# A change to a kernel

A Trainium2 kernel in raw Bass. Each change is traced through the code before it is run; then its result is given, and at the end why.

## The inputs

From the reference program:

~~~python
D_MODEL = 1024
BATCH = 1
SEQ = 512
DEPTH = 2
DEC_BATCH = 1
DEC_SEQ = 32
PAST_LEN = 512
CHUNK = 64
QBLK = 128
EPS = 1e-6
MLA_HEADS = 8
NOPE_DIM = 64
ROPE_DIM = 32
V_DIM = 64
Q_LORA = 384
KV_LORA = 256
ROPE_THETA = 10000.0
MLA_SCALE = (NOPE_DIM + ROPE_DIM) ** -0.5
DSA_HEADS = 8
DSA_KV_HEADS = 2
DSA_GROUP = DSA_HEADS // DSA_KV_HEADS
DSA_HEAD_DIM = 64
DSA_SCALE = DSA_HEAD_DIM ** -0.5
IDX_HEADS = 8
IDX_DIM = 64
IDX_W_SCALE = (IDX_HEADS ** -0.5) * (IDX_DIM ** -0.5)
TOPK_MAX = 256
NUM_BUCKETS = 32
MAX_DISTANCE = 128
W_A = MLA_HEADS * V_DIM
W_B = DSA_HEADS * DSA_HEAD_DIM
SPLIT_SIZES = (Q_LORA, KV_LORA, ROPE_DIM, W_A,
               W_B, DSA_KV_HEADS * DSA_HEAD_DIM, DSA_KV_HEADS * DSA_HEAD_DIM,
               IDX_HEADS * IDX_DIM, IDX_DIM, IDX_HEADS, W_B,
               D_MODEL, D_MODEL)
IN_WIDTH = sum(SPLIT_SIZES)
kernel_name = "hybrid_mla_dsa_streaming_step"
_drawn_inputs = setup_inputs
def setup_inputs(seed: int = 0) -> dict:
    key = jax.random.key(seed)
    ks = jax.random.split(key, 24)
    nrm = jax.random.normal
    f32 = jnp.float32
    H = MLA_HEADS
    return {
        "x_prompt": nrm(ks[0], (BATCH, SEQ, D_MODEL), f32),
        "x_sample": nrm(ks[1], (DEC_BATCH, DEC_SEQ, D_MODEL), f32),
        "c_prompt": nrm(ks[2], (BATCH, D_MODEL), f32),
        "c_sample": nrm(ks[3], (DEC_BATCH, D_MODEL), f32),
        "cache_ckv": nrm(ks[4], (DEPTH, DEC_BATCH, PAST_LEN, KV_LORA), f32),
        "cache_krope": nrm(ks[5], (DEPTH, DEC_BATCH, PAST_LEN, ROPE_DIM), f32),
        "cache_kb": nrm(ks[6], (DEPTH, DEC_BATCH, PAST_LEN, DSA_KV_HEADS, DSA_HEAD_DIM), f32),
        "cache_vb": nrm(ks[7], (DEPTH, DEC_BATCH, PAST_LEN, DSA_KV_HEADS, DSA_HEAD_DIM), f32),
        "cache_kidx": nrm(ks[8], (DEPTH, DEC_BATCH, PAST_LEN, IDX_DIM), f32),
        "w_ada": nrm(ks[9], (DEPTH, D_MODEL, 3 * D_MODEL), f32) * (0.5 * D_MODEL ** -0.5),
        "b_ada": nrm(ks[10], (DEPTH, 3 * D_MODEL), f32) * 0.01,
        "g_norm": 1.0 + 0.02 * nrm(ks[11], (DEPTH, D_MODEL), f32),
        "w_in": nrm(ks[12], (DEPTH, D_MODEL, IN_WIDTH), f32) * D_MODEL ** -0.5,
        "g_qnorm": 1.0 + 0.02 * nrm(ks[13], (DEPTH, Q_LORA), f32),
        "w_uq": nrm(ks[14], (DEPTH, Q_LORA, H * (NOPE_DIM + ROPE_DIM)), f32) * Q_LORA ** -0.5,
        "g_kvnorm": 1.0 + 0.02 * nrm(ks[15], (DEPTH, KV_LORA), f32),
        "w_ukv": nrm(ks[16], (DEPTH, KV_LORA, H * (NOPE_DIM + V_DIM)), f32) * KV_LORA ** -0.5,
        "w_oa": nrm(ks[17], (DEPTH, W_A, D_MODEL), f32) * W_A ** -0.5,
        "w_ob": nrm(ks[18], (DEPTH, W_B, D_MODEL), f32) * W_B ** -0.5,
        "w_out": nrm(ks[19], (DEPTH, D_MODEL, D_MODEL), f32) * D_MODEL ** -0.5,
        "rel_bias": nrm(ks[20], (NUM_BUCKETS, DSA_HEADS), f32) * 0.5,
        "g_final": 1.0 + 0.02 * nrm(ks[21], (D_MODEL,), f32),
    }
def setup_inputs(seed=0):
    import zlib
    import numpy as np
    out = dict(_drawn_inputs(seed))
    spreads = {}
    factors = {'cache_ckv': 5.827,
     'cache_krope': 8.0,
     'cache_kb': 3.404,
     'cache_vb': 2.799,
     'cache_kidx': 3.151,
     'b_ada': 4.138,
     'g_norm': 2.914,
     'g_qnorm': 8.0,
     'w_uq': 3.434,
     'g_kvnorm': 2.855,
     'rel_bias': 5.596,
     'g_final': 2.743}
    for name, (base, spread) in spreads.items():
        noise = np.random.default_rng([zlib.crc32(name.encode()), seed]).standard_normal(out[name].shape)
        drawn = base * np.exp(spread * noise) if base else spread * noise
        out[name] = __import__('jax').numpy.asarray(drawn.astype(out[name].dtype))
    for name, factor in factors.items():
        out[name] = (out[name] * factor).astype(out[name].dtype)
    return out
~~~

## The kernel

This version passes the check below. Parts that the changes do not touch are left out, as marked.

~~~python
from contextlib import ExitStack
import numpy as np
import concourse.bass as bass
from concourse import mybir
from concourse.alu_op_type import AluOpType as ALU
F32 = mybir.dt.float32
BF16 = mybir.dt.bfloat16
F32R = mybir.dt.float32r
ACT = mybir.ActivationFunctionType
AX = mybir.AxisListType
P = 128
D = 1024
TP, TS = 512, 32
NT = TP + TS
HF = NT // 2
PAST = 512
DEPTH = 2
KD = D // P
NH = 8
NOPE, ROPE, VD = 64, 32, 64
QL, KVL = 384, 256
# ... lines 22 to 25 left out
DSA_SCALE = float(HD ** -0.5)
IDX_SCALE = float((NH ** -0.5) * (HD ** -0.5))
TOPK_P, TOPK_S = TP // 4, (PAST + TS) // 4
CHUNK = 64
MASKED = 1e30
UNSEEN = -3.0e38
TAKEN = -3.4e38
CUT = -3.2e38
NQ = TP // P
DOFF, ND = 543, 672
EARLY_GB = 2
FIRST_DSA = 2 + NH * NQ
ADA_STEP = 6
RING = 3
SLOT = 1024
SPLIT = ("kx", "qi", "vb", "ga", "ckv", "cq", "gb", "qb", "kb", "ma", "mb", "wx")
# ... lines 42 to 52 left out
    for tile, before in zip(used[2:] + [("wx", 0), ("wx", 1)], used):
# ... lines 54 to 74 left out
def bank_jobs():
    j = [("kx", 0, b) for b in range(2)] + [("qi", t, b) for t in range(4) for b in range(2)]
    j += [("vb", 0, b) for b in range(2)]
# ... lines 78 to 90 stand in the diff
    s += [("dp", h, i) for h in range(NH) for i in range(NQ)]
    s += [("ds", g, 0) for g in range(2)]
    return s
# ... lines 94 to 98 left out
def half(b):
    return slice(b * HF, (b + 1) * HF)
def build(nc, A):
# ... lines 102 to 105 left out
    job_no = {j: i for i, j in enumerate(jobs)}
    steps = attention_steps()
    NS = len(steps)
    splits = [(k, n) for k, n, _, _ in tiles if k in SPLIT]
# ... lines 110 to 115 left out
    with ExitStack() as ctx:
        def sb(name, shape, dt=F32):
            return ctx.enter_context(nc.sbuf_tensor(name, shape, dt))
        def sem(name):
            return ctx.enter_context(nc.semaphore(name))
# ... lines 121 to 127 left out
        bias_s = sb("bias_s", [P, 2, NT])
        gate_a = sb("gate_a", [P, 4, NT])
        gate_b = sb("gate_b", [P, 4, NT])
        wide = sb("wide", [P, 4352 + 4096 + 2048])
        xT = wide[:, 0:4352].rearrange("p (k t) -> p k t", k=KD)
# ... lines 133 to 151 left out
        ckv = sb("ckv", [P, 2, NT])
        ck_s = sb("ck_s", [P, 2, NT])
        cv_s = sb("cv_s", [P, 5, KVL])
# ... lines 155 to 164 left out
        cq = probs
        pT = sb("pT", [P, 2, 5 * P])
        rstd = [pT[:, n, 0:NT] for n in range(2)]
        logit = sb("logit", [P, 2, NT])
        tmp = logit
        squares = sb("squares", [P, 3, NT])
        unread = squares.rearrange("p a t -> p (a t)")[:, 0:D]
        sel = {i: sb(f"sel{i}", [P, n], BF16) for i, n in ((1, 256), (2, 384), (3, 512), (4, NT))}
# ... lines 173 to 175 left out
        ones = sb("ones", [P, P])
        ident = sb("ident", [P, P])
        swap = sb("swap", [P, P])
# ... lines 179 to 184 left out
        silu_c = sb("silu_c", [P, 2, D])
# ... lines 186 to 190 left out
        mod = sb("mod", [P, 24, 2])
        amp = sb("amp", [P, KD, 2])
        eps = sb("eps", [P, 1])
# ... lines 194 to 198 left out
        ps = ctx.enter_context(nc.psum_tensor("ps", [P, 2, 512], F32))
# ... lines 200 to 202 left out
        def w(kind, n):
            return ring[:, slot_of[kind, n], :]
# ... lines 205 to 208 left out
        x_dram = nc.dram_tensor("x_between", [P, KD, NT], F32, kind="Internal").ap()
# ... lines 210 to 234 left out
        s_prod = sem("ada_products")
        s_sum = sem("ada_sums")
        s_sq = sem("first_squared")
        s_st = sem("first_summed")
        s_rt = sem("first_root")
        s_pre = sem("prelude_vector")
# ... lines 241 to 254 stand in the diff
                             ).then_inc(s_c, 16)
                for dst, src in ((relb[:, :], A["relb"]), (onehot, A["onehot"])):
                    sp.dma_start(dst, src).then_inc(s_bias_in, 16)
                for g in range(8):
# ... lines 259 to 261 left out
                    if g == 1:
                        for dst, src in ((ones[:, :], A["ones"]), (xT, A["xT"])):
                            sp.dma_start(dst, src).then_inc(s_x, 16)
# ... lines 265 to 267 left out
                for dst, src in ((b_ada[:, :], A["b_ada"][DEPTH - 1]), (g_x[:, :], A["g_x"][DEPTH - 1]),
                                 (masks_f, A["masks"]), (repeat_f, A["repeat"]),
                                 (ident[:, :], A["ident"]), (swap[:, :], A["swap"]), (rope_cos[:, :], A["cos"]), (rope_sin[:, :], A["sin"]),
                                 (g_fin[:, :], A["g_fin"])):
                    sp.dma_start(dst, src).then_inc(s_const, 16)
                sp.dma_start(x_dram, A["xT"]).then_inc(s_xout, 16)
                sp.wait_ge(s_bsb, 1)
# ... lines 275 to 280 stand in the diff
                    sp.dma_start(bias_s[TS * r:TS * r + TS, :, :], bass.AP(
                        tensor=scratch.tensor, offset=r * ND + DOFF - PAST - (TS - 1),
                        ap=[[1, TS], [4 * ND, 2], [1, NT]])).then_inc(s_btab, 16)
            @block.tensor
            def _(pe):
# ... lines 286 to 297 left out
            def _(act):
                act.wait_ge(s_c, 16)
                for g in range(2):
                    act.activation(th[:, g, :], silu_c[:, g, :], ACT.Tanh, scale=0.5).then_inc(s_tanh, 1)
# ... lines 302 to 316 stand in the diff
                        act.wait_ge(s_st, k - 2)
                    act.activation(squares[:, k % 3, :], xT[:, k, :], ACT.Square).then_inc(s_sq, 1)
                act.wait_ge(s_st, KD)
# ... lines 320 to 326 stand in the diff
            def _(pool):
# ... lines 328 to 338 stand in the diff
            def _(dve):
                chain = [0]
                def link(ins):
                    chain[0] += 1
                    ins.then_inc(s_pre, 1)
                    dve.wait_ge(s_pre, chain[0])
                link(dve.memset(eps[:, :], EPS))
                for g in range(2):
                    dve.wait_ge(s_tanh, g + 1)
                    dve.scalar_tensor_tensor(out=silu_c[:, g, :], in0=th[:, g, :], scalar=1.0, in1=silu_c[:, g, :],
                                             op0=ALU.add, op1=ALU.mult).then_inc(s_silu, 1)
# ... lines 350 to 371 left out
        s_wlo = sem("weights_lo_ready")
# ... lines 373 to 386 left out
        s_xsq = sem("x_squared")
        s_xsum = sem("x_squares_added")
        s_xst = sem("x_squares_summed")
        s_xrt = sem("x_root_taken")
        s_xin = sem("x_scaled")
        s_full = sem("bank_full")
        s_free = [sem(f"bank_free{b}") for b in range(3)]
# ... lines 394 to 401 left out
        s_sel = sem("selection_ready")
        s_gin = sem("gate_inputs_ready")
        s_gad = sem("gate_product")
        s_gat = sem("gates_ready")
# ... lines 406 to 409 left out
        s_lno = sem("latents_normed")
# ... lines 411 to 414 left out
        s_qrw = sem("rotary_queries_copied")
# ... lines 416 to 430 left out
        s_xup = sem("x_updated")
        s_vch = sem("vector_chain")
        s_ach = sem("scalar_chain")
        s_gch = sem("pool_chain")
        s_out = sem("outputs_stored")
# ... lines 436 to 458 left out
        first_of_use[NS - 2] = 2 + 2 * NH
        used_up = {}
        for n in range(24):
# ... lines 462 to 468 stand in the diff
            used_up[tile] = (s_wlo, i + 1)
# ... lines 470 to 475 stand in the diff
                def _(sp):
                    for dst, src in ((b_ada, A["b_ada"]), (g_x, A["g_x"]), (g_q, A["g_q"]), (g_kv, A["g_kv"])):
                        sp.dma_start(dst[:, :], src[layer]).then_inc(s_par, 16)
                    for n, (kind, t, p, width) in enumerate(tiles):
                        if (kind, t) == ("wx", 5):
                            sp.wait_ge(s_xout, 16)
                            for g in range(2):
                                sp.wait_ge(s_m, 8 * g + 8)
                                sp.dma_start(xT[:, 4 * g:4 * g + 4, :], x_dram[:, 4 * g:4 * g + 4, :]).then_inc(s_xld[g], 16)
# ... lines 485 to 508 left out
                def _(pe):
                    def loaded(kind, n):
                        pe.wait_ge(s_w[slot_of[kind, n]], 16 * load_no[kind, n])
                    def bank(job):
                        i = job_no[job]
                        if i >= 3:
                            pe.wait_ge(s_free[i % 3], i // 3)
                        return pj[i % 3]
# ... lines 517 to 521 left out
                    def project(job):
                        kind, t, b = job
                        pe.wait_ge(s_wlo, split_no[kind, t] + 1)
                        out = bank(job)
                        for k in range(KD):
                            last = three(out[:, 0:HF], (kind, t), k, b)
                        last.then_inc(s_full, 1)
# ... lines 529 to 594 left out
                    wt = w("uk", 0)[:, 0:1024].rearrange("p (c n) -> p c n", c=2)
                    for t in range(4):
# ... lines 597 to 600 left out
                        last.then_inc(s_full, 1)
                    loaded("uv", 0)
                    wt = w("uv", 0)[:, 0:1024].rearrange("p (c n) -> p c n", c=2)
                    for t in range(NQ):
                        out = bank(("uv", t, 0))
                        for c in range(2):
                            last = pe.matmul(out[:, :], ckv[:, c, P * t:P * t + P], wt[:, c, :],
# ... lines 608 to 635 stand in the diff
                    pe.wait_ge(s_qn, 8)
                    for h in range(NH):
                        if h % 4 == 0:
                            loaded("ukt", h // 4)
                        wt = ring[0:64, slot_of["ukt", h // 4], 0:1024].rearrange("p (h c) -> p h c", h=4)
# ... lines 641 to 708 left out
                    def values(s):
# ... lines 710 to 733 left out
                        if s == 1:
                            pe.wait_ge(s_oev, 1)
                            loaded("uvs", 0)
                            wt = w("uvs", 0)[:, 0:1024].rearrange("p (c n) -> p c n", c=2)
# ... lines 738 to 742 left out
                    for s in range(NS + 3):
                        if s < NS:
                            scores(s)
                        if 0 <= s - 2 < NS:
                            turn(s - 2)
                        if s - 3 >= 0:
# ... lines 749 to 754 stand in the diff
                        for b in range(2):
                            for a, (kind, src) in enumerate((("ya", gate_a), ("yb", gate_b))):
                                out = bank((kind, f, b))
                                for k in range(4):
                                    last = pe.matmul(out[:, 0:HF], w8("wo", f)[:, 4 * a + k, :], src[:, k, half(b)],
# ... lines 760 to 772 stand in the diff
                    def link(ins):
                        chain[0] += 1
                        ins.then_inc(s_ach, 1)
                        act.wait_ge(s_ach, chain[0])
                    def full(job):
                        i = job_no[job]
                        act.wait_ge(s_full, i + 1)
                        return pj[i % 3]
                    def free(ins, job):
                        ins.then_inc(s_free[job_no[job] % 3], 1)
# ... lines 783 to 795 left out
                    prepared = [0]
# ... lines 797 to 877 left out
                    act.activation(rstd[0].rearrange("p (b t) -> p b t", b=2), ps[:, :, 0:HF], ACT.Sqrt,
                                   bias=eps[:, :], scale=1.0 / KVL).then_inc(s_lrt, 1)
                    act.wait_ge(s_lst, 5)
                    for b in range(2):
                        last = act.activation(rstd[1][:, half(b)], pt[b][:, 0:HF], ACT.Sqrt,
                                              bias=eps[:, :], scale=1.0 / QL)
# ... lines 884 to 891 left out
                    act.wait_ge(s_out, 16)
                    for t in range(4):
                        src = full(("uk", t, 0))
                        act.activation(k_mla[0:64, 2 * t, :], src[0:64, :], ACT.Copy)
                        act.activation(k_mla[0:64, 2 * t + 1, :], src[64:128, :], ACT.Copy).then_inc(s_kv, 1)
                        act.wait_ge(s_kv, t + 1)
                        act.sem_inc(s_free[job_no["uk", t, 0] % 3], 1)
                    for t in range(NQ):
                        act.activation(v_mla[:, t, :], full(("uv", t, 0))[:, :], ACT.Copy).then_inc(s_kv, 1)
# ... lines 901 to 906 stand in the diff
                            act.activation(q_mla[0:64, 2 * t, half(b)], src[0:64, 0:HF], ACT.Copy)
# ... lines 908 to 919 stand in the diff
                    act.activation(qa_s[:, :, :].rearrange("p c n -> p (c n)"), po[:, :], ACT.Copy).then_inc(s_qac, 1)
                    def exp(s):
                        kind, h, i = steps[s]
# ... lines 923 to 925 left out
                        if kind[0] == "m":
# ... lines 927 to 931 left out
                            scale = 1.0
                        else:
                            src, scale = logit[:, s % 2, 0:n], -1.0
                        act.activation(dst, src, ACT.Exp, bias=negmax[:, s % 4:s % 4 + 1], scale=scale,
                                       accum_out=total[:, s % 4:s % 4 + 1]).then_inc(s_exp, 1)
# ... lines 937 to 953 left out
                    def project_out(job):
# ... lines 955 to 958 left out
                        if kind in ("qb", "kb"):
                            sparse_in[0] += 1
                            if kind == "qb":
                                end = HF if b == 0 else TP - HF
                                dst = reverse(qb[:, t, 0:TP], b * HF, b * HF + end)
                                ins = act.activation(dst, src[:, 0:end], ACT.Copy, scale=-DSA_SCALE)
                                if b:
                                    ins = act.activation(reverse(qb[:, t, TP:NT], 0, TS), src[:, end:HF], ACT.Copy,
                                                         scale=-DSA_SCALE)
# ... lines 968 to 971 left out
                        else:
                            merge_in[0] += 1
                            th = th_a if kind == "ma" else th_b
                            act.activation(th[:, t, half(b)], src, ACT.Tanh, scale=0.5).then_inc(s_mth, 1)
                            act.wait_ge(s_mth, merge_in[0])
                        act.sem_inc(s_free[job_no[job] % 3], 1)
                    for s in range(NS + 2):
# ... lines 979 to 982 left out
                        for job in fill_at.get(s - 1, ()):
                            filler(job)
                    for f in range(8):
# ... lines 986 to 1002 stand in the diff
                    def link(ins):
                        chain[0] += 1
                        ins.then_inc(s_vch, 1)
                        dve.wait_ge(s_vch, chain[0])
                    def full(job):
                        i = job_no[job]
                        dve.wait_ge(s_full, i + 1)
                        return pj[i % 3]
                    def free(ins, job):
                        ins.then_inc(s_free[job_no[job] % 3], 1)
# ... lines 1013 to 1047 left out
                    for n, (i, h) in enumerate(isteps):
# ... lines 1049 to 1052 left out
                        acc = widx[i][0:m, :]
                        weight = wi[0:m, i, h:h + 1]
                        if h == 0:
                            dve.tensor_scalar(acc, src, weight, None, ALU.mult).then_inc(s_iac, 1)
                        else:
                            dve.scalar_tensor_tensor(out=acc, in0=src, scalar=weight, in1=acc,
                                                     op0=ALU.mult, op1=ALU.add).then_inc(s_iac, 1)
# ... lines 1060 to 1074 stand in the diff
                        last = dve.scalar_tensor_tensor(out=ckv[:, c, :], in0=ckv[:, c, :], scalar=g_kv[:, c:c + 1],
                                                        in1=rstd[0], op0=ALU.mult, op1=ALU.mult)
                    last.then_inc(s_lno, 1)
                    link(dve.reciprocal(rstd[1], rstd[1]))
                    for c in range(3):
# ... lines 1080 to 1086 stand in the diff
                            job = ("uqs", r, b)
                            dve.wait_ge(s_qrw, 2 * r + b + 1)
                            dve.tensor_tensor(rope1[:, :], pT[:, r, half(b)], rope_cos[:, half(b)], ALU.mult)
                            link(dve.tensor_tensor(rope2[:, :], full(job)[:, 0:HF], rope_sin[:, half(b)], ALU.mult))
                            dve.sem_inc(s_free[job_no[job] % 3], 1)
                            for j in range(4):
                                rows = slice(32 * j, 32 * j + 32)
                                last = dve.tensor_tensor(q_mla[64:96, 4 * r + j, half(b)], rope1[rows, :], rope2[rows, :],
# ... lines 1095 to 1100 stand in the diff
                        n = P * (i + 1)
                        mx = negmax[:, s % 4:s % 4 + 1]
                        if kind == "ms":
                            ins = dve.tensor_reduce(mx, ps[:, :, 0:HF], AX.XY, ALU.max, negate=True)
                        elif kind == "mp":
                            ins = dve.tensor_reduce(mx, ps[:, s % 2, 0:n], AX.X, ALU.max, negate=True)
                        elif kind == "dp":
                            if h == 0 and i == 0:
                                dve.wait_ge(s_btab, 80)
                                dve.wait_ge(s_gat, 16)
# ... lines 1111 to 1159 left out
                    def adaptive(n, g):
                        if g == 0:
                            dve.wait_ge(s_w[slot_of["ada", n]], 16 * load_no["ada", n])
                        dve.tensor_tensor_reduce(unread, w("ada", n)[:, 0:D], silu_c[:, g, :],
                                                 1.0, 0.0, ALU.mult, ALU.add, mod[:, n, g:g + 1]).then_inc(s_ada, 1)
                        dve.wait_ge(s_ada, 2 * n + g + 1)
                    for s in range(NS + 4):
                        if s - 4 in ends:
                            outputs(s - 4)
                        if s - 4 == 1:
                            sample_outputs()
                        if s < NS:
# ... lines 1172 to 1177 stand in the diff
                    for g in range(2):
                        last = dve.scalar_tensor_tensor(out=mod[:, 16:24, g], in0=mod[:, 16:24, g], scalar=0.5,
                                                        in1=b_ada[:, 16:24], op0=ALU.mult, op1=ALU.add)
                    link(last)
                    link(dve.tensor_scalar(mod[:, 16:24, :], mod[:, 16:24, :], 0.5, None, ALU.mult))
                    dve.wait_ge(s_mth, 32)
                    for f in range(8):
                        for b in range(2):
# ... lines 1186 to 1190 left out
                            dve.sem_inc(s_free[job_no[jb] % 3], 1)
                            dve.wait_ge(s_free[job_no[ja] % 3], job_no[ja] // 3 + 1)
                            if f:
                                dve.wait_ge(s_mlo, 2 * f + b - 1)
# ... lines 1195 to 1226 stand in the diff
                    split = [0]
                    def rest(count=1):
                        for _ in range(count):
                            n = split[0]
                            split[0] += 1
                            pool.wait_ge(s_whi, n + 1)
# ... lines 1233 to 1240 stand in the diff
                    rest(2)
                    pool.wait_ge(s_wlo, 3)
                    pool.wait_ge(s_cache, 16 * 7)
# ... lines 1244 to 1246 left out
                    pool.tensor_copy(kr_s[64:96, TP:NT], kr[64:96, TP:NT]).then_inc(s_kxc, 1)
# ... lines 1248 to 1250 left out
                    def gate(gt, t, b):
# ... lines 1252 to 1254 left out
                        th, v = tmp[:, k % 2, 0:HF], tmp[:, k % 2, HF:NT]
                        pool.tensor_tensor(th, th, v, ALU.mult).then_inc(s_gad, 1)
                        pool.wait_ge(s_gad, k + 1)
                        pool.tensor_tensor(gt[:, t, half(b)], th, v, ALU.add).then_inc(s_gat, 1)
                    for t in range(4):
                        for b in range(2):
                            gate(gate_a, t, b)
                        rest()
                    rest(5)
                    for t in range(EARLY_GB):
# ... lines 1265 to 1278 stand in the diff
                            gate(gate_b, t, b)
                        rest()
                    rest(5)
                    pool.wait_ge(s_qkb, 10)
                    pool.tensor_copy(kb_s[:, TP:NT], kb[:, TP:NT]).then_inc(s_gch, 1)
                    pool.tensor_copy(qb_s[:, :].rearrange("p (a q) -> p a q", a=4), qb[:, :, TP:NT]).then_inc(s_gch, 1)
# ... lines 1285 to 1294 left out
        with nc.Block() as block:
            @block.vector
            def _(dve):
# ... lines 1298 to 1301 left out
            def _(sp):
# ... lines 1303 to 1312 left out
def _constants():
# ... lines 1314 to 1322 left out
    return {
# ... lines 1324 to 1326 left out
        "repeat": np.tile(np.eye(TS)[::-1], (1, 4)).astype(np.float32),
        "cos": np.tile(np.concatenate([cos, cos]), (4, 1)).astype(np.float32),
        "sin": np.tile(np.concatenate([-sin, sin]), (4, 1)).astype(np.float32),
# ... lines 1330 to 1334 left out
def _weights(l, w_ada, w_in, w_uq, w_ukv, w_oa, w_ob, w_out):
# ... lines 1336 to 1339 left out
    uk = ukv[:, :, 0:NOPE].reshape(KVL, NH * NOPE)
    uv = ukv[:, :, NOPE:].reshape(KVL, NH * VD)
    ob = w_ob[l].reshape(2, 4, 64, D).transpose(1, 0, 2, 3).reshape(4 * P, D)
    whole = {"uk": _tile(uk, slice(None)), "uv": _tile(uv, slice(None)), "uvs": _tile(uv, slice(None)),
             "vb": _tile(w_in[l], O_VB + r(P)),
             "kb": _tile(w_in[l], O_KB + r(P))}
    spans = {"qi": O_QI, "ga": O_GA, "ckv": O_CKV, "cq": O_CQ, "ma": O_MA, "mb": O_MB}
    parts = []
    for kind, t, p, width in stored_tiles():
        if kind == "ada":
            a = w_ada[(l + 1) % DEPTH if t < 16 else l][:, span(0, t)].T
        elif kind in whole:
            a = whole[kind]
        elif kind == "kx":
            a = np.concatenate([_tile(w_in[(l + 1) % DEPTH], np.concatenate([O_KI + r(64), O_KR + r(32), O_WI + r(NH)])),
                                np.zeros((P, KD, 24), np.float32)], axis=2)
        elif kind in spans:
            a = _tile(w_in[l], span(spans[kind], t))
# ... lines 1358 to 1365 stand in the diff
        elif kind == "ukt":
            a = ukv[:, 4 * t:4 * t + 4, 0:NOPE].transpose(2, 1, 0)
        elif kind == "wo":
            a = np.concatenate([_tile(w_oa[l], span(0, t)), _tile(ob, span(0, t))], axis=1)
# ... lines 1370 to 1374 left out
def kernel(x_prompt, x_sample, c_prompt, c_sample, cache_ckv, cache_krope, cache_kb, cache_vb, cache_kidx,
# ... lines 1376 to 1380 left out
        np.asarray(a) for a in (x_prompt, x_sample, c_prompt, c_sample, cache_ckv, cache_krope, cache_kb, cache_vb,
                                cache_kidx, w_ada, b_ada, g_norm, w_in, g_qnorm, w_uq, g_kvnorm, w_ukv, w_oa, w_ob,
                                w_out, rel_bias, g_final))
# ... lines 1384 to 1388 left out
    ins.update(
        xT=x.T.reshape(KD, P, NT).transpose(1, 0, 2), c=c, relb=rel_bias,
# ... lines 1391 to 1394 left out
        ckv=cache_ckv[:, 0].reshape(DEPTH, 4, P, KVL).transpose(0, 2, 1, 3),
# ... lines 1396 to 1423 left out
    return tuple(np.ascontiguousarray(a) for a in out)
~~~

## The check

Each version is built for the chip and then run in the instruction-level simulator with its race detector on. The run must end, and the outputs must be finite and agree with the reference within bounds. A version can fail by a data race, a semaphore race, a deadlock, NaN or inf, wrong values, a read of memory that it has not written, or a refusal by the build. The simulator fills memory that was never written with NaN and refuses most reads of bytes that still belong to an earlier tile.

## Change 1, to the kernel above

~~~diff
--- before.py
+++ after.py
@@ -78,13 +78,17 @@
     for k, n in (("ga", 4), ("ckv", 2), ("cq", 3), ("gb", EARLY_GB)):
         j += [(k, t, b) for t in range(n) for b in range(2)]
     j += [("uk", t, 0) for t in range(4)] + [("uv", t, 0) for t in range(4)]
-    j += [("uqn", t, b) for t in range(4) for b in range(2)]
-    j += [(k, r, b) for k in ("uqr", "uqs") for r in range(2) for b in range(2)]
+    j += [("uqr", r, b) for r in range(2) for b in range(2)]
+    j += [("uqn", t, b) for t in range(2) for b in range(2)]
+    j += [("uqs", r, b) for r in range(2) for b in range(2)]
+    j += [("uqn", t, b) for t in range(2, 4) for b in range(2)]
     j += fillers()
     for f in range(8):
         j += [(k, f, b) for b in range(2) for k in ("ya", "yb")]
-    j += [("wx", f, b) for f in range(8) for b in range(2)]
+    j += [("wx", f, b) for f, b in last_order()]
     return j
+def last_order():
+    return [(f, b) for f in range(6) for b in range(2)] + [(6, 0), (7, 0), (6, 1), (7, 1)]
 def attention_steps():
     s = [("ms", m, 0) for m in range(2)]
     s += [("mp", h, i) for h in range(NH) for i in range(NQ)]
@@ -241,14 +245,14 @@
         ada_pair = [wide[:, o:o + 2 * D].rearrange("p (a k) -> p a k", a=2) for o in (4352, 4352 + 2 * D, 4352 + 4 * D)]
         ada_pair += [buf.rearrange("p a t -> p (a t)")[:, o:o + 2 * D].rearrange("p (a k) -> p a k", a=2)
                      for buf, o in ((gate_a, 0), (qb, 0), (ring, 0), (bias_p, 0), (bias_p, 2 * D))]
-        pool_tiles = (2, 5, 8, 11)
+        pool_tiles = (2, 4, 7, 9, 12)
         summed = ck_s.rearrange("p a t -> p (a t)")[:, 0:D]
-        prod = gate_b.rearrange("p a t -> p (a t)")[:, 0:2 * D].rearrange("p (a k) -> p a k", a=2)
+        th = gate_b.rearrange("p a t -> p (a t)")[:, 0:2 * D].rearrange("p (a k) -> p a k", a=2)
+        prod = [th[:, 0, :], th[:, 1, :]] + [buf.rearrange("p a t -> p (a t)")[:, 0:D] for buf in (bias_s, ckv)]
         with nc.Block() as block:
             onehot = probs[0:NBK, 0:2, :].rearrange("p a t -> p (a t)")[:, 0:ND]
             masks_f = pT[:, 1, 0:3 * P].rearrange("p (a c) -> p a c", a=3)
             repeat_f = pT[0:TS, 1, 3 * P:4 * P]
-            th = prod
             @block.sync
             def _(sp):
                 sp.dma_start(silu_c[:, :, :], bass.AP(tensor=A["c"].tensor, offset=0, ap=[[0, P], [D, 2], [1, D]])
@@ -275,6 +279,7 @@
                 sp.dma_start(scratch, tmp[0:NH, :, :].rearrange("p a t -> p (a t)")[:, 0:ND]).then_inc(s_bout, 16)
                 sp.wait_ge(s_bout, 16)
                 sp.wait_ge(s_sums_done, 1)
+                sp.wait_ge(s_sum, 2 * len(pool_tiles))
                 sp.dma_start(bias_p[:, :, :], bass.AP(
                     tensor=scratch.tensor, offset=DOFF - 384 - (P - 1), ap=[[1, P], [ND, NH], [1, TP]])).then_inc(s_btab, 16)
                 for r in range(4):
@@ -302,15 +307,18 @@
                 act.wait_ge(s_brow, 1)
                 act.activation(tmp[0:NH, :, :].rearrange("p a t -> p (a t)")[:, 0:ND].rearrange("p (b n) -> p b n", b=2),
                                turned[0:NH, :, 0:ND // 2], ACT.Copy).then_inc(s_bsb, 1)
-                def tile_sums(n):
-                    act.wait_ge(s_prod, n + 1)
-                    for g in range(2):
-                        act.activation(cv_s.rearrange("p a t -> p (a t)")[:, 0:D], prod[:, g, :], ACT.Copy,
-                                       accum_out=mod[:, pool_tiles[n], g:g + 1]).then_inc(s_sum, 1)
-                        act.wait_ge(s_sum, 2 * n + g + 1)
+                def sums(count):
+                    for _ in range(count):
+                        n = summed_up[0]
+                        summed_up[0] += 1
+                        act.wait_ge(s_prod, n + 1)
+                        act.activation(cv_s.rearrange("p a t -> p (a t)")[:, 0:D], prod[n % 4], ACT.Copy,
+                                       accum_out=mod[:, pool_tiles[n // 2], n % 2:n % 2 + 1]).then_inc(s_sum, 1)
+                        act.wait_ge(s_sum, n + 1)
+                summed_up = [0]
                 for k in range(KD):
-                    if k % 3 == 0:
-                        tile_sums(k // 3)
+                    if k in (0, 3, 6):
+                        sums(2)
                     if k == 0:
                         act.wait_ge(s_x, 32)
                     if k >= 3:
@@ -320,7 +328,7 @@
                 act.wait_ge(s_pre, 1)
                 act.activation(rstd[0].rearrange("p (b t) -> p b t", b=2), ps[:, :, 0:HF], ACT.Sqrt,
                                bias=eps[:, :], scale=1.0 / D).then_inc(s_rt, 1)
-                tile_sums(3)
+                sums(2 * len(pool_tiles) - summed_up[0])
                 act.wait_ge(s_kx0, 16)
                 act.activation(w_hi[:, 0, :], ring[:, 2, :], ACT.Copy).then_inc(s_kx0h, 1)
             @block.gpsimd
@@ -328,11 +336,11 @@
                 pool.wait_ge(s_silu, 2)
                 for n, t in enumerate(pool_tiles):
                     pool.wait_ge(s_first[t // 2], 16)
-                    if n:
-                        pool.wait_ge(s_sum, 2 * n)
                     for g in range(2):
-                        last = pool.tensor_tensor(prod[:, g, :], ada_pair[t // 2][:, t % 2, :], silu_c[:, g, :], ALU.mult)
-                    last.then_inc(s_prod, 1)
+                        if 2 * n + g >= 4:
+                            pool.wait_ge(s_sum, 2 * n + g - 3)
+                        pool.tensor_tensor(prod[(2 * n + g) % 4], ada_pair[t // 2][:, t % 2, :], silu_c[:, g, :],
+                                           ALU.mult).then_inc(s_prod, 1)
                 pool.wait_ge(s_kx0h, 1)
                 pool.tensor_tensor(w_lo[:, 0, :], ring[:, 2, :], w_hi[:, 0, :].bitcast(F32), ALU.subtract)
             @block.vector
@@ -462,7 +470,7 @@
             used_up["ada", n] = (s_ada, 2 * n + 2)
         for j, i in job_no.items():
             k, t, _ = j
-            k, t = {"uk": ("uk", 0), "uv": ("uv", 0), "uqn": ("uq", t // 2), "uqr": ("uq", 2), "ya": ("wo", t), "yb": ("wo", t)}.get(k, (k, t))
+            k, t = {"uk": ("uk", 0), "uv": ("uv", 0), "uqn": ("uq", 1 + t // 2), "uqr": ("uq", 0), "ya": ("wo", t), "yb": ("wo", t)}.get(k, (k, t))
             if (k, t) not in used_up or used_up[k, t][1] < i + 1:
                 used_up[k, t] = (s_full, i + 1)
         for tile, i in split_no.items():
@@ -470,6 +478,7 @@
         used_up["ukt", 0] = (s_qap, 1)
         used_up["ukt", 1] = (s_qap, 2)
         used_up["uvs", 0] = (s_oat, 1)
+        added = {job: n + 1 for n, job in enumerate(j for j in last_order() if j[0])}
         with nc.Fori(0, DEPTH) as layer:
             with nc.Block() as block:
                 @block.sync
@@ -608,28 +617,29 @@
                                              start=(c == 0), stop=(c == 1))
                         last.then_inc(s_full, 1)
                     pe.wait_ge(s_lno, 2)
+                    wt = w("uq", 0)[:, 0:768].rearrange("p (a c n) -> p a c n", a=2, c=3)
+                    loaded("uq", 0)
+                    for r in range(2):
+                        for b in range(2):
+                            out = bank(("uqr", r, b))
+                            for c in range(3):
+                                last = pe.matmul(out[:, 0:HF], wt[:, r, c, :], cq[:, c, half(b)], start=(c == 0), stop=(c == 2))
+                            last.then_inc(s_full, 1)
                     for t in range(4):
-                        loaded("uq", t // 2)
-                        wt = w("uq", t // 2)[:, 0:768].rearrange("p (a c n) -> p a c n", a=2, c=3)
+                        if t == 2:
+                            for r in range(2):
+                                for b in range(2):
+                                    pe.wait_ge(s_qrw, 2 * r + b + 1)
+                                    pe.matmul(bank(("uqs", r, b))[:, 0:HF], swap[:, :], pT[:, r, half(b)],
+                                              start=True, stop=True).then_inc(s_full, 1)
+                        loaded("uq", 1 + t // 2)
+                        wt = w("uq", 1 + t // 2)[:, 0:768].rearrange("p (a c n) -> p a c n", a=2, c=3)
                         for b in range(2):
                             out = bank(("uqn", t, b))
                             for c in range(3):
                                 last = pe.matmul(out[:, 0:HF], wt[:, t % 2, c, :], cq[:, c, half(b)],
                                                  start=(c == 0), stop=(c == 2))
                             last.then_inc(s_full, 1)
-                    loaded("uq", 2)
-                    wt = w("uq", 2)[:, 0:768].rearrange("p (a c n) -> p a c n", a=2, c=3)
-                    for r in range(2):
-                        for b in range(2):
-                            out = bank(("uqr", r, b))
-                            for c in range(3):
-                                last = pe.matmul(out[:, 0:HF], wt[:, r, c, :], cq[:, c, half(b)], start=(c == 0), stop=(c == 2))
-                            last.then_inc(s_full, 1)
-                    for r in range(2):
-                        for b in range(2):
-                            pe.wait_ge(s_qrw, 2 * r + b + 1)
-                            pe.matmul(bank(("uqs", r, b))[:, 0:HF], swap[:, :], pT[:, r, half(b)],
-                                      start=True, stop=True).then_inc(s_full, 1)
                     for c in range(2):
                         last = pe.transpose(pt[0][0:TS, P * c:P * c + P], ckv[:, c, TP:NT], ident[:, :])
                     last.then_inc(s_ctr, 1)
@@ -749,6 +759,9 @@
                             values(s - 3)
                         for job in fill_at.get(s, ()):
                             project(job)
+                    def new_squares(b):
+                        pe.wait_ge(s_xsum, added[7, b])
+                        pe.matmul(ps[:, b, 0:HF], ones[:, :], squares[:, 2, half(b)], start=True, stop=True).then_inc(s_xst, 1)
                     pe.wait_ge(s_oev, 3 + 2 * NH)
                     for f in range(8):
                         loaded("wo", f)
@@ -760,13 +773,11 @@
                                                      start=(k == 0), stop=(k == 3))
                                 last.then_inc(s_full, 1)
                     pe.wait_ge(s_mlo, 16)
-                    for f in range(8):
-                        for b in range(2):
-                            project(("wx", f, b))
-                    pe.wait_ge(s_xsum, 7)
-                    for b in range(2):
-                        last = pe.matmul(ps[:, b, 0:HF], ones[:, :], squares[:, 2, half(b)], start=True, stop=True)
-                    last.then_inc(s_xst, 1)
+                    for f, b in last_order():
+                        if (f, b) == (7, 1):
+                            new_squares(0)
+                        project(("wx", f, b))
+                    new_squares(1)
                 @block.scalar
                 def _(act):
                     chain = [0]
@@ -901,6 +912,12 @@
                         act.wait_ge(s_kv, 4 + t + 1)
                         act.sem_inc(s_free[job_no["uv", t, 0] % 3], 1)
                     act.wait_ge(s_lno, 2)
+                    for r in range(2):
+                        for b in range(2):
+                            job = ("uqr", r, b)
+                            act.activation(pT[:, r, half(b)], full(job)[:, 0:HF], ACT.Copy).then_inc(s_qrw, 1)
+                            act.wait_ge(s_qrw, 2 * r + b + 1)
+                            act.sem_inc(s_free[job_no[job] % 3], 1)
                     for t in range(4):
                         for b in range(2):
                             src = full(("uqn", t, b))
@@ -908,12 +925,6 @@
                             act.activation(q_mla[0:64, 2 * t + 1, half(b)], src[64:128, 0:HF], ACT.Copy).then_inc(s_qn, 1)
                             act.wait_ge(s_qn, 2 * t + b + 1)
                             act.sem_inc(s_free[job_no["uqn", t, b] % 3], 1)
-                    for r in range(2):
-                        for b in range(2):
-                            job = ("uqr", r, b)
-                            act.activation(pT[:, r, half(b)], full(job)[:, 0:HF], ACT.Copy).then_inc(s_qrw, 1)
-                            act.wait_ge(s_qrw, 2 * r + b + 1)
-                            act.sem_inc(s_free[job_no[job] % 3], 1)
                     act.wait_ge(s_ctr, 1)
                     act.activation(cv_s[0:TS, 4, :], pt[0][0:TS, 0:KVL], ACT.Copy).then_inc(s_ctc, 1)
                     act.wait_ge(s_qap, 2)
@@ -986,17 +997,20 @@
                         for b in range(2):
                             act.wait_ge(s_m, 2 * f + b + 1)
                             act.activation(h_hi[:, f, half(b)], probs[:, 2, half(b)], ACT.Copy).then_inc(s_mhi, 1)
-                    for k in range(KD):
-                        if prepared[0] < len(splits):
+                    for n, (f, b) in enumerate(last_order()):
+                        if b == 0 and prepared[0] < len(splits):
                             prepare()
-                        act.wait_ge(s_xup, k + 1)
-                        act.dma_start(x_dram[:, k, :], xT[:, k, :]).then_inc(s_out, 16)
-                        if k >= 3:
-                            act.wait_ge(s_xsum, k - 2)
-                        act.activation(squares[:, k % 2 if k else 2, :], xT[:, k, :], ACT.Square).then_inc(s_xsq, 1)
-                    act.wait_ge(s_xst, 1)
-                    act.activation(rstd[0].rearrange("p (b t) -> p b t", b=2), ps[:, :, 0:HF], ACT.Sqrt,
-                                   bias=eps[:, :], scale=1.0 / D).then_inc(s_xrt, 1)
+                        act.wait_ge(s_xup, n + 1)
+                        if f >= 3:
+                            act.wait_ge(s_xsum, added[f - 2, b])
+                        act.activation(squares[:, f % 2 if f else 2, half(b)], xT[:, f, half(b)],
+                                       ACT.Square).then_inc(s_xsq, 1)
+                        if b:
+                            act.dma_start(x_dram[:, f, :], xT[:, f, :]).then_inc(s_out, 16)
+                        if (f, b) in ((6, 1), (7, 1)):
+                            act.wait_ge(s_xst, f - 5)
+                            act.activation(rstd[0][:, half(f - 6)], ps[:, f - 6, 0:HF], ACT.Sqrt,
+                                           bias=eps[:, :], scale=1.0 / D).then_inc(s_xrt, 1)
                 @block.vector
                 def _(dve):
                     chain = [0]
@@ -1060,15 +1074,16 @@
                         dve.wait_ge(s_iac, n + 1)
                         if h == NH - 1 and i < 4:
                             link(dve.memset(acc[0:CHUNK, width - CHUNK:width], UNSEEN))
-                    def select(i):
+                    def select(i, rounds, end=True):
                         m = P if i < 4 else TS
                         acc = widx[i][0:m, :]
-                        for _ in range((TOPK_P if i < 4 else TOPK_S) // 8):
+                        for _ in range(rounds):
                             link(dve.max(top8[0:m, :], acc))
                             link(dve.match_replace(acc, top8[0:m, :], acc, TAKEN))
-                        dve.tensor_scalar(sel[i][0:m, :], acc, CUT, MASKED, ALU.is_gt, ALU.mult).then_inc(s_sel, 1)
+                        if end:
+                            dve.tensor_scalar(sel[i][0:m, :], acc, CUT, MASKED, ALU.is_gt, ALU.mult).then_inc(s_sel, 1)
                     for i in (1, 2, 3):
-                        select(i)
+                        select(i, TOPK_P // 8)
                     dve.wait_ge(s_lrt, 2)
                     link(dve.reciprocal(rstd[0], rstd[0]))
                     for c in range(2):
@@ -1080,7 +1095,7 @@
                         last = dve.scalar_tensor_tensor(out=cq[:, c, :], in0=cq[:, c, :], scalar=g_q[:, c:c + 1],
                                                         in1=rstd[1], op0=ALU.mult, op1=ALU.mult)
                     last.then_inc(s_lno, 1)
-                    select(4)
+                    select(4, TOPK_S // 8 - 7, end=False)
                     dve.wait_ge(s_out, 16)
                     for r in range(2):
                         for b in range(2):
@@ -1095,6 +1110,7 @@
                                                          ALU.add)
                             last.then_inc(s_qr, 1)
                             dve.wait_ge(s_qr, 2 * r + b + 1)
+                    select(4, 3, end=False)
                     def row_max(s):
                         kind, h, i = steps[s]
                         dve.wait_ge(s_sco, s + 1)
@@ -1172,6 +1188,8 @@
                             row_max(s)
                         if 0 <= s - 1 < NS:
                             norm(s - 1)
+                        if ADA_STEP - 4 <= s < ADA_STEP:
+                            select(4, 1, end=(s == ADA_STEP - 1))
                         if 0 <= s - ADA_STEP < 48:
                             adaptive(*divmod(s - ADA_STEP, 2))
                     modulation(dve, link)
@@ -1195,32 +1213,38 @@
                             dve.tensor_tensor(probs[:, 2, half(b)], probs[:, 0, 0:HF], probs[:, 1, 0:HF],
                                               ALU.add).then_inc(s_m, 1)
                             dve.wait_ge(s_m, 2 * f + b + 1)
-                    def add_squares(k):
-                        dve.wait_ge(s_xsq, k + 1)
-                        dve.tensor_tensor(squares[:, 2, :], squares[:, 2, :], squares[:, k % 2, :],
-                                          ALU.add).then_inc(s_xsum, 1)
-                        dve.wait_ge(s_xsum, k)
-                    for f in range(8):
+                    def add_squares(n):
+                        f, b = last_order()[n]
+                        if f:
+                            dve.wait_ge(s_xsq, n + 1)
+                            acc = squares[:, 2, half(b)]
+                            dve.tensor_tensor(acc, acc, squares[:, f % 2, half(b)], ALU.add).then_inc(s_xsum, 1)
+                            dve.wait_ge(s_xsum, added[f, b])
+                    for n, (f, b) in enumerate(last_order()):
                         dve.wait_ge(s_xld[f // 4], 16)
-                        for b in range(2):
-                            job = ("wx", f, b)
-                            src = full(job)
-                            end = HF if b == 0 else TP - HF
-                            x = xT[:, f, b * HF:b * HF + end]
-                            last = dve.scalar_tensor_tensor(out=x, in0=src[:, 0:end], scalar=mod[:, 16 + f, 0:1], in1=x,
-                                                            op0=ALU.mult, op1=ALU.add)
-                            if b:
-                                x = xT[:, f, TP:NT]
-                                last = dve.scalar_tensor_tensor(out=x, in0=src[:, end:HF], scalar=mod[:, 16 + f, 1:2],
-                                                                in1=x, op0=ALU.mult, op1=ALU.add)
-                            link(last)
-                            dve.sem_inc(s_free[job_no[job] % 3], 1)
-                        dve.sem_inc(s_xup, 1)
-                        if f >= 2:
-                            add_squares(f - 1)
-                    add_squares(7)
-                    dve.wait_ge(s_xrt, 1)
-                    dve.reciprocal(rstd[0], rstd[0]).then_inc(s_vch, 1)
+                        job = ("wx", f, b)
+                        src = full(job)
+                        end = HF if b == 0 else TP - HF
+                        x = xT[:, f, b * HF:b * HF + end]
+                        last = dve.scalar_tensor_tensor(out=x, in0=src[:, 0:end], scalar=mod[:, 16 + f, 0:1], in1=x,
+                                                        op0=ALU.mult, op1=ALU.add)
+                        if b:
+                            x = xT[:, f, TP:NT]
+                            last = dve.scalar_tensor_tensor(out=x, in0=src[:, end:HF], scalar=mod[:, 16 + f, 1:2],
+                                                            in1=x, op0=ALU.mult, op1=ALU.add)
+                        last.then_inc(s_xup, 1)
+                        dve.wait_ge(s_xup, n + 1)
+                        dve.sem_inc(s_free[job_no[job] % 3], 1)
+                        if 0 < n < 13:
+                            add_squares(n - 1)
+                        elif n == 13:
+                            add_squares(12)
+                            add_squares(13)
+                    add_squares(14)
+                    add_squares(15)
+                    for b in range(2):
+                        dve.wait_ge(s_xrt, b + 1)
+                        link(dve.reciprocal(rstd[0][:, half(b)], rstd[0][:, half(b)]))
                     dve.drain()
                 @block.gpsimd
                 def _(pool):
@@ -1233,8 +1257,9 @@
                             slot = (n + 1) % 2
                             pool.tensor_tensor(w_lo[:, slot, :], w(*splits[n]), w_hi[:, slot, :].bitcast(F32),
                                                ALU.subtract).then_inc(s_wlo, 1)
-                    rest()
                     for k in range(1, KD, 2):
+                        if k == 5:
+                            rest()
                         pool.wait_ge(s_hhi, k + 1)
                         last = pool.tensor_tensor(h_lo[:, k, :], squares[:, k // 2 % 2, :], h_hi[:, k, :].bitcast(F32),
                                                   ALU.subtract).then_inc(s_hp, 1)
@@ -1265,14 +1290,12 @@
                         for b in range(2):
                             gate(gate_b, t, b)
                         rest()
+                    pool.wait_ge(s_lno, 1)
+                    pool.tensor_copy(ck_s[:, :, TP:NT], ckv[:, :, TP:NT]).then_inc(s_gch, 1)
                     pool.wait_ge(s_qr, 4)
-                    pool.wait_ge(s_gat, 8 + 2 * EARLY_GB)
-                    pool.wait_ge(s_wlo, split[0])
+                    pool.wait_ge(s_gch, 1)
                     pool.tensor_copy(qr_s[64:96, :].rearrange("p (h q) -> p h q", h=NH),
                                      q_mla[64:96, :, TP:NT]).then_inc(s_gch, 1)
-                    pool.wait_ge(s_lno, 1)
-                    pool.wait_ge(s_gch, 1)
-                    pool.tensor_copy(ck_s[:, :, TP:NT], ckv[:, :, TP:NT]).then_inc(s_gch, 1)
                     pool.wait_ge(s_gch, 2)
                     for t in range(EARLY_GB, 4):
                         for b in range(2):
@@ -1358,8 +1381,8 @@
         elif kind in ("gb", "qb"):
             a = _tile(w_in[l], pair(O_GB if kind == "gb" else O_QB, t))
         elif kind == "uq":
-            if t < 2:
-                cols = [np.concatenate([96 * h + r(64) for h in (2 * q, 2 * q + 1)]) for q in (2 * t, 2 * t + 1)]
+            if t:
+                cols = [np.concatenate([96 * h + r(64) for h in (2 * q, 2 * q + 1)]) for q in (2 * t - 2, 2 * t - 1)]
             else:
                 cols = [np.concatenate([96 * h + 64 + r(32) for h in range(4 * g, 4 * g + 4)]) for g in range(2)]
             a = np.stack([_tile(w_uq[l], c) for c in cols], axis=1)
~~~

### Trace

1. Hunks in order.
- `bank_jobs`: uqr, uqn 0-1, uqs, uqn 2-3; `wx` jobs follow `last_order()`.
- Prelude: five `pool_tiles`, four product buffers (two in `gate_b`, then `bias_s`, `ckv`), `th` as its own name, a new `sp` wait on `s_sum`, per-half sums on the scalar engine.
- `used_up`, PE, scalar and `_weights` hunks: tile `uq` 0 becomes rotary, 1 and 2 become nope.
- `added` and the end of the layer: halves of `squares`, counts of `s_xup`, `s_xsq`, `s_xsum`, `s_xst`, `s_xrt`.
- Vector: `select(4)` split in pieces.
- Pool: first `rest()` moved to k == 5; `ck_s` copy now before `qr_s`, two waits removed.

2. Prelude products. Product m = 2n+g goes to `prod[m % 4]`, and from m = 4 waits `s_sum >= m-3`. Product 4 waits 1, which is sum 0, the reader of `prod[0]`. Product 9 waits 6, which is sum 5, the reader of `prod[1]`. Sums run 2, 2, 2 at k = 0, 3, 6, then 10-6 = 4; each waits `s_prod >= n+1`, and `mod[:, pool_tiles[n // 2], n % 2...]` gives tile and g. `th` shares bytes with `prod[0]` and `prod[1]`, but `pool.wait_ge(s_silu, 2)` follows the vector reads of `th`. `summed_up` is assigned before the first call.

3. Does a table DMA hit the product buffers or a pending source? `bias_s` and `bias_p` are written by `sp` only after the new `sp.wait_ge(s_sum, 2 * len(pool_tiles))`, which is 10. Tile 12 is pair 6, in `bias_p`, so that wait covers the pool's read too. `ckv` is [P, 2, 544], 1088 columns, enough for 1024. Does the wait close a cycle? Sums 6 to 9 come after `s_st` of KD and `s_pre` of 1. The printed parts of these need xT loads and vector work, neither behind this `sp` wait. The vector's own tile loop is left out; the pool and scalar counts agree.

4. Tile and job mapping. `_weights` t = 0 gives rotary columns; t = 1 gives q = 0, 1 and t = 2 gives q = 2, 3. PE uses `uq` 0 for uqr, and `1 + t // 2` for uqn: t = 0, 1 to tile 1, t = 2, 3 to tile 2, with `wt[:, t % 2, ...]` matching. `used_up` has the same mapping. All three are 2·3·128 = 768 wide, so no slot grows. Tiles 0, 1, 2 are still first used in that order.

5. Banks of the uq section. With the first uqr job at i, the PE order is i..i+3 uqr, i+4..i+7 uqn, i+8..i+11 uqs, i+12..i+15 uqn, as in `bank_jobs`. The scalar engine drains uqr, then all uqn; the vector engine drains uqs. Could this hang? uqs waits `s_qrw` (scalar, already past uqr) and a bank three jobs back (uqn, scalar). uqn t = 2 waits banks of uqs, freed by the vector after `select(4, 10 rounds)` and `s_out` of 16. That vector work needs no later uqn. A bank's frees come from two engines, but job i+3 is not written until `s_free[i % 3] >= i // 3 + 1`, so the increments on one semaphore are in sequence. No hang here.

6. pT. `rstd` lies in pT and uqr results overwrite it sooner than before. `act.wait_ge(s_lno, 2)` stands in front, and the second increment is on the last `cq` product, the last reader of `rstd[1]`. That closes it.

7. `select(4)`. TOPK_S = 544 // 4 = 136, so 17 rounds. Pieces: 17-7 = 10, then 3, then one each at s = 2, 3, 4, 5: 17. `end` defaults to True, is False for the first two calls, and becomes true at s = 5, so `s_sel` gets its fourth increment once. ds and dp steps begin at 2+32 = 34, far later. Every round goes through `link`, so each max and replace waits for its predecessor. Is `widx[4]` still intact through step 5? Its allocation and the `s_sel` waits are in left-out lines; nothing printed writes those bytes.

8. Pool's first `rest()`. The prelude has split the first kx tile, so `rest()` n = 0 is for a later job. Formerly it preceded every `h_lo`, so `s_whi >= 1` was reachable without any pool product and still is. Products k = 1 and 3 wait for `s_hhi` 2 and 4; a dependency of these on `s_wlo` would be in left-out lines. The number of `rest()` calls is unchanged.

9. Pool copies. `ck_s` waits `s_lno` 1 (ckv normed) and makes `s_gch` 1; `qr_s` waits `s_qr` 4 and makes 2. A consumer waiting for 2 sees both. One waiting for 1 to get queries would break; those waits are left out. The removed waits on `s_gat` and `s_wlo` were on the pool's own earlier work, and the copies read neither result. Whether `qr_s` shares bytes with anything those products touch is left out; the printed lines show no such overlap.

10. Layer end, numbering. `last_order`: (0,0)..(5,1) are n = 0..11, then (6,0) 12, (7,0) 13, (6,1) 14, (7,1) 15. `added`: (1,0) = 1, (5,1) = 10, (6,0) = 11, (7,0) = 12, (6,1) = 13, (7,1) = 14. The vector adds in the same order: trip n = 2 adds entry 1, which is (0,1) and is skipped; n = 3 adds entry 2 = (1,0) after `s_xsq` 3, which also covers both halves of f = 0. n = 12 adds entry 11, count 10. n = 13 adds 12 and 13, counts 11 and 12. After the loop come 13 and 14.

11. Reuse of `squares`. Slot f % 2 of half b was last used by f-2; the scalar waits `added[f - 2, b]`. At (3,0) that is `added[1,0]` = 1, given by the vector at n = 3 before its n = 6 update. At (7,1) it is `added[5,1]` = 10. Each closes.

12. Does the reordered end hang? Scalar n = 14 squares, then waits `s_xst >= 1`. PE does `new_squares(0)` after project (6,1), waiting `s_xsum` 12, which the vector reaches at its n = 13 using `s_xsq` 14 from scalar n = 13. No cycle. Project (7,1) is n = 15 and needs bank n = 12 freed, already so. Scalar n = 15 then squares, giving `s_xsq` 16; the vector adds 14 and 15; PE sees 14 and runs `new_squares(1)`; scalar waits `s_xst` 2. A `prepare()` at n = 13 waiting for (6,1) to be done would also resolve: PE's n = 14 needs only bank n = 11.

13. Weights of two tiles are live together now: (7,0) precedes (6,1). `w_lo` has two slots, `(n + 1) % 2`, so neighbours wx 6 and 7 sit apart. The ring's `used_up` takes the larger job number, so wx 6 is held until (6,1). The guard inside `prepare` is left out.

14. PSUM and output. `new_squares(0)` writes ps bank 0 and is read after `s_xst` 1; `new_squares(1)` writes bank 1. Bank 0's square root and bank 1's matmul are in different banks; the Trainium skill's page on PSUM says different banks do not collide. Each matmul has `start=True`. The roots write separate halves of `rstd[0]` with `s_xrt` 1 and 2, and the vector waits `b + 1` for each. The x DMA for f is issued at (f,1) after `s_xup` n+1, when (f,0) is earlier in the same queue, and that count is waited on by the vector itself. Eight DMAs remain, so `s_out` totals hold.

15. Weighing. No printed line yields a fault. The riskiest new access is `new_squares(0)` reading half 0 while the vector engine continues with half 1; `pe.wait_ge(s_xsum, added[7, b])` with value 12 closes it. The open residue is unprinted, such as `widx[4]`'s storage through step 5, the consumers of `s_gch`, and the guard in `prepare`. The forecast is a pass.

Verdict before the run: it passes the check (chance of passing: 78 in 100).

### Result

The version passed the check.

## Why change 1 passed

A near version deadlocked:

~~~text
DeadlockException: Deadlock detected!
simulate(): machine quiescent with 12 timeline(s) still parked — deadlock:
  Core 0: DVE waits for PE, PE waits for DVE.
  The program has branches, so an instruction said to be still to come may never run.
  Core 0: DVE is stuck at I-7175 (TensorScalarPtr, kernel.py:1229): bank_full (Sem155) is 151 and must be >= 152. PE I-965 (Matmult, kernel.py:530) adds 1 on each pass of its loop, and PE is stuck in that loop at I-4615; 151 more instructions would add to it.
[cut]
~~~

From that version to this one:

~~~diff
--- before.py
+++ after.py
@@ -761,5 +761,5 @@
                             project(job)
                     def new_squares(b):
-                        pe.wait_ge(s_xsum, 13 + b)
+                        pe.wait_ge(s_xsum, added[7, b])
                         pe.matmul(ps[:, b, 0:HF], ones[:, :], squares[:, 2, half(b)], start=True, stop=True).then_inc(s_xst, 1)
                     pe.wait_ge(s_oev, 3 + 2 * NH)
~~~

The change could most easily have hung at the end of the layer, where PE waits on vector sums before issuing the last projection. `last_order()` ends (6,0), (7,0), (6,1), (7,1), and PE calls `new_squares(0)` between (6,1) and (7,1).

The vector engine's `s_xsum` stands at 10 after trip n = 12. Trip 13 runs `add_squares(12)` and `add_squares(13)`, which brings it to 12. Trip 14 adds nothing, and counts 13 and 14 come only after the loop. The loop's trip 15 waits for bank (7,1), which PE projects after `new_squares(0)`. So 12 is the highest count PE can ask for there, and `pe.wait_ge(s_xsum, added[7, b])` asks for exactly 12 when b = 0. For b = 1 it asks for 14, after (7,1) has been projected.

The near version asked for `13 + b`. With b = 0 that is 13, the sum of (6,1), which lies behind the vector's wait for (7,1). The message shows the vector at `bank_full` 151 needing 152, likely job (7,1), while PE is stuck at I-4615, likely the matmul of `new_squares(0)`; the message does not name that wait.

The rule comes from the code and the message: a wait must not need an increment that its own engine's later work enables.

On a chip. No chip run of this version is shown, and a pass in the simulator leaves that open.

The trace in hindsight. The forecast was right. Steps 10 and 12 decided it: their counts, 12 for (7,0) and 13 for (6,1), are the ones that matter.

Step 3, "written by `sp` only after": `ada_pair[6]` lies in `bias_p` and must be filled before the pool reads it for tile 12, so before `s_sum` 10. Step 5, "a bank three jobs back (uqn, scalar)": for the last uqs, i+11, that is i+8, a uqs freed by the vector. Step 13, "`used_up` takes the larger job number": wx is split, so `used_up[tile] = (s_wlo, i + 1)` overrides it.

Steps 3, 7, 8, 9 and 13 left doubts on unprinted lines: the vector's tile loop, `widx[4]`, `s_hhi` dependencies, `s_gch` consumers, `prepare`. The pass settles them for the simulator.

To carry over. When a reduction is split into halves and its matmul moves ahead of the last projection, recount which sums the adding engine can post before it waits for that projection, and check that the new wait asks for no more.
